# A change to a kernel

A Trainium2 kernel in Tile. Each change is traced through the code before it is run; then its result is given, and at the end why.

## The inputs

From the reference program:

~~~python
D_MODEL = 1024
BATCH = 1
SEQ = 1024
DEPTH = 1
CHUNK = 64
Q_BLOCK = 128
ATT_HEADS = 8
HEAD_DIM = 64
ATT_WIDTH = ATT_HEADS * HEAD_DIM
LRU_WIDTH = D_MODEL - ATT_WIDTH
LRU_BLOCKS = 8
LRU_BLOCK_DIM = LRU_WIDTH // LRU_BLOCKS
CONV_WIDTH = 4
LRU_C = 8.0
D_FF = -(-8 * D_MODEL // (3 * 256)) * 256
IN_WIDTH = 3 * ATT_WIDTH + ATT_HEADS + 2 * LRU_WIDTH
NORM_EPS = 1e-6
kernel_name = "hymba_fox_rglru_swiglu_layer"
_drawn_inputs = setup_inputs
def setup_inputs(seed: int = 0) -> dict:
    key = jax.random.key(seed)
    ks = jax.random.split(key, 20)
    f32 = jnp.float32
    nrm = lambda k, shape, s: jax.random.normal(k, shape, f32) * s
    x = jax.random.normal(ks[0], (BATCH, SEQ, D_MODEL), f32)
    norm1_g = 1.0 + nrm(ks[1], (DEPTH, D_MODEL), 0.02)
    w_in = nrm(ks[2], (DEPTH, D_MODEL, IN_WIDTH), D_MODEL ** -0.5)
    q_norm_g = 1.0 + nrm(ks[3], (DEPTH, HEAD_DIM), 0.02)
    k_norm_g = 1.0 + nrm(ks[4], (DEPTH, HEAD_DIM), 0.02)
    b_f = 2.0 + nrm(ks[5], (DEPTH, ATT_HEADS), 0.5)
    conv_w = nrm(ks[6], (DEPTH, CONV_WIDTH, LRU_WIDTH), CONV_WIDTH ** -0.5)
    conv_b = nrm(ks[7], (DEPTH, LRU_WIDTH), 0.01)
    w_a = nrm(ks[8], (DEPTH, LRU_BLOCKS, LRU_BLOCK_DIM, LRU_BLOCK_DIM), LRU_BLOCK_DIM ** -0.5)
    b_a = nrm(ks[9], (DEPTH, LRU_WIDTH), 0.01)
    w_x = nrm(ks[10], (DEPTH, LRU_BLOCKS, LRU_BLOCK_DIM, LRU_BLOCK_DIM), LRU_BLOCK_DIM ** -0.5)
    b_x = nrm(ks[11], (DEPTH, LRU_WIDTH), 0.01)
    ac = jax.random.uniform(ks[12], (DEPTH, LRU_WIDTH), f32, 0.9, 0.999)
    a0 = ac ** (1.0 / LRU_C)
    lam = jnp.log(a0) - jnp.log1p(-a0)
    attn_out_g = 1.0 + nrm(ks[13], (DEPTH, ATT_WIDTH), 0.02)
    lru_out_g = 1.0 + nrm(ks[14], (DEPTH, LRU_WIDTH), 0.02)
    w_out = nrm(ks[15], (DEPTH, D_MODEL, D_MODEL), D_MODEL ** -0.5)
    norm2_g = 1.0 + nrm(ks[16], (DEPTH, D_MODEL), 0.02)
    w_gate = nrm(ks[17], (DEPTH, D_MODEL, D_FF), D_MODEL ** -0.5)
    w_up = nrm(ks[18], (DEPTH, D_MODEL, D_FF), D_MODEL ** -0.5)
    w_down = nrm(ks[19], (DEPTH, D_FF, D_MODEL), D_FF ** -0.5)
    return {"x": x, "norm1_g": norm1_g, "w_in": w_in, "q_norm_g": q_norm_g,
            "k_norm_g": k_norm_g, "b_f": b_f, "conv_w": conv_w, "conv_b": conv_b,
            "w_a": w_a, "b_a": b_a, "w_x": w_x, "b_x": b_x, "lam": lam,
            "attn_out_g": attn_out_g, "lru_out_g": lru_out_g, "w_out": w_out,
            "norm2_g": norm2_g, "w_gate": w_gate, "w_up": w_up, "w_down": w_down}
def setup_inputs(seed=0):
    import zlib
    import numpy as np
    out = dict(_drawn_inputs(seed))
    spreads = {}
    factors = {'q_norm_g': 5.483,
     'k_norm_g': 6.994,
     'b_a': 21.635,
     'b_x': 8.0,
     'attn_out_g': 58.458,
     'lru_out_g': 66.734,
     'norm2_g': 14.359}
    for name, (base, spread) in spreads.items():
        noise = np.random.default_rng([zlib.crc32(name.encode()), seed]).standard_normal(out[name].shape)
        drawn = base * np.exp(spread * noise) if base else spread * noise
        out[name] = jnp.asarray(drawn.astype(out[name].dtype))
    for name, factor in factors.items():
        out[name] = (out[name] * factor).astype(out[name].dtype)
    return out
~~~

## The kernel

This version passes the check below. Parts that the changes do not touch are left out, as marked.

~~~python
import math
from contextlib import ExitStack
import concourse.bass as bass
import concourse.tile as tile
from concourse import mybir
from concourse.masks import make_identity
from concourse._compat import with_exitstack
F32 = mybir.dt.float32
F32R = mybir.dt.float32r
BF16 = mybir.dt.bfloat16
I32 = mybir.dt.int32
AF = mybir.ActivationFunctionType
# ... lines 13 to 16 left out
P = 128
S = 1024
D = 1024
H = 8
HD = 64
AW = 512
FF = 2816
NB = S // P
# ... lines 25 to 29 left out
def hymba_layer(ctx: ExitStack, tc: tile.TileContext, x, norm1_g, w_in, q_norm_g, k_norm_g, b_f,
# ... lines 31 to 36 left out
    cp = ctx.enter_context(tc.tile_pool(name="cp", bufs=1))
    sl = ctx.enter_context(tc.tile_pool(name="sl", bufs=1))
    dr = ctx.enter_context(tc.tile_pool(name="dr", bufs=1, space=DRAM))
    psp = ctx.enter_context(tc.tile_pool(name="psp", bufs=1, space=PSUM))
    def slot(tag, name, dt=F32, shape=(P, 1024)):
        return sl.tile(list(shape), dt, tag=tag, name=name)
    def big(tag, name, shape=(P, 4, 1024)):
        return sl.tile(list(shape), F32R, tag=tag, name=name)
    BANKS = {"st": 3, "o": 2, "mx": 2, "tr": 1}
    A4, B4 = ("st", "st", "st", "tr"), ("o", "o", "mx", "mx")
    def bank(tag, name):
        return psp.tile([P, 512], F32, tag=tag, name=name, bufs=BANKS[tag])
# ... lines 49 to 52 left out
    def split(src, h, l, gain=None):
        if gain is None:
            act.copy(out=h, in_=src)
            dve.tensor_sub(out=l, in0=src, in1=f32(h))
        else:
            act.activation(out=h, in_=src, func=AF.Copy, scale=gain)
            dve.scalar_tensor_tensor(out=l, in0=src, scalar=gain, in1=f32(h), op0=ALU.mult, op1=ALU.subtract)
# ... lines 60 to 71 left out
    def hs(half):
        return slice(half * 512, (half + 1) * 512)
    xt = [None] * NB
# ... lines 75 to 85 left out
    for half in range(2):
        pe.matmul(gps[half], ones1[0:1, :], grow[0:1, hs(half)], start=True, stop=True)
# ... lines 88 to 97 left out
    bft = cp.tile([P, H], F32, name="bft")
    nlc = cp.tile([P, 4], F32, name="nlc")
    rsR = cp.tile([P, NB], F32, name="rsR")
    rsA = cp.tile([P, NB], F32, name="rsA")
    ss1 = cp.tile([P, NB], F32, name="ss1")
    rs1 = cp.tile([P, NB], F32, name="rs1")
    ss2 = cp.tile([P, NB], F32, name="ss2")
    rs2 = cp.tile([P, NB], F32, name="rs2")
    fz = cp.tile([P, H, NB], F32, name="fz")
    Ag, Lg, CW, CB, BA, BX, LM, QG, KG = 0, 4, 8, 24, 28, 32, 36, 40, 41
    def col(i):
        return vcol[:, i:i + 1]
    fd = dr.tile([2, H, S], F32, name="fd")
    rd = dr.tile([H, S], F32, name="rd")
    x1d = dr.tile([S, D], F32, name="x1d")
    def small_constants():
# ... lines 114 to 118 left out
        for r0, n, src in ((Ag, 4, attn_out_g), (Lg, 4, lru_out_g), (CB, 4, conv_b), (BA, 4, b_a), (BX, 4, b_x), (LM, 4, lam)):
            sp.dma_start(out=vrow[r0:r0 + n, :], in_=src[0].rearrange("(t p) -> t p", p=P))
        sp.dma_start(out=vrow[CW:CW + 16, :], in_=conv_w[0].rearrange("j (t p) -> (j t) p", p=P))
        for r0, src in ((QG, q_norm_g), (KG, k_norm_g)):
            for o in range(2):
                sp.dma_start(out=vrow[r0:r0 + 1, o * HD:(o + 1) * HD], in_=src[0:1, :])
        sp.dma_start(out=bft, in_=b_f[0:1, :].broadcast_to([P, H]))
# ... lines 126 to 128 left out
        dve.tensor_scalar(out=vcol[:, QG:QG + 1], in0=vcol[:, QG:QG + 1], scalar1=1.0 / math.sqrt(HD), scalar2=None, op0=ALU.mult)
        lm = vcol[:, LM:LM + 4]
# ... lines 131 to 133 left out
        dve.scalar_tensor_tensor(out=e4, in0=lm, scalar=-1.0, in1=lm, op0=ALU.mult, op1=ALU.max)
        act.activation(out=e4, in_=e4, func=AF.Exp, scale=-1.0)
# ... lines 136 to 139 left out
        dve.tensor_scalar(out=d4, in0=lm, scalar1=-1.0, scalar2=0.0, op0=ALU.mult, op1=ALU.max)
# ... lines 141 to 151 left out
    def transposed_split(xn, b, dst):
        for kg in range(2):
            ps = any_bank(f"tp{b}_{kg}")
            for j in range(4):
                kc = kg * 4 + j
                pe.transpose(ps[:, j * P:(j + 1) * P], xn[:, kc * P:(kc + 1) * P], ident)
            h, l = dst(b, kg)
            split(ps.rearrange("p (k t) -> p k t", k=4), h, l)
# ... lines 160 to 162 left out
    hT = [(lambda kc: hA[:, kc], lambda kc: hB[kc // 4][:, kc % 4]),
          (lambda kc: hC[:, kc], lambda kc: hD[kc // 4][:, kc % 4])]
    def norm1_block(b):
        xn = slot("r%d" % (b % 2), f"xn{b}")
        act.activation(out=xn, in_=xt[b], func=AF.Square, accum_out=ss1[:, b:b + 1])
        rstd(rs1[:, b:b + 1], ss1[:, b:b + 1], D, neghalf[:, 0:1])
        if b == 0:
            for half in range(2):
                dve.scalar_tensor_tensor(out=xn[:, hs(half)], in0=xt[b][:, hs(half)], scalar=rs1[:, b:b + 1], in1=gps[half], op0=ALU.mult, op1=ALU.mult)
            for half in range(2):
                act.copy(out=gbc[:, hs(half)], in_=gps[half])
        else:
            dve.scalar_tensor_tensor(out=xn, in0=xt[b], scalar=rs1[:, b:b + 1], in1=gbc, op0=ALU.mult, op1=ALU.mult)
        ts = slice((b % 4) * P, (b % 4 + 1) * P)
        def dst(b, kg):
            if b < 4:
                return hA[:, kg * 4:kg * 4 + 4, ts], hB[kg][:, :, ts]
            return hC[:, kg * 4:kg * 4 + 4, ts], hD[kg][:, :, ts]
        transposed_split(xn, b, dst)
    VW = 65
    KA, QA, KB, QB = range(4)
    sets = [None, None]
    QM = [None, None]
    stage = {}
# ... lines 187 to 203 stand in the diff
        rows = slice(o * HD, (o + 1) * HD)
        for dst, src in ((QM[o][:HD, :], "qh"), (kbs[h % 3][:HD, :], "kh")):
            sp.dma_start(out=f32(dst), in_=f32(stage[src][rows, :]))
        sp.dma_start(out=f32(kbs[h % 3][65:67, :]), in_=fd[:, h, :])
    def load_rest(h):
        o, s = h % 2, sets[h % 2]
        rows = slice(o * HD, (o + 1) * HD)
        for dst, src in ((s[:HD, QA, :], "qh"), (s[:HD, KA, :], "kh"), (s[:HD, QB, :], "ql"), (s[HD:, KA, :], "kl"),
                         (s[HD:, QA, :], "qh")):
            sp.dma_start(out=f32(dst), in_=f32(stage[src][rows, :]))
    def max_steps(h):
        s, qm, kb = sets[h % 2], QM[h % 2], kbs[h % 3]
        nm = cp.tile([P, 16], F32, tag="nm", name=f"nm{h}", bufs=2)
        steps = []
        def mk_step(qb):
            def step():
                n = qb + 1
                for ch, (j0, j1) in enumerate([(0, min(n, 4))] + ([(4, n)] if n > 4 else [])):
                    nk = (j1 - j0) * P
                    ps = bank("mx", f"mx{h}_{qb}_{ch}")
                    w = max(nk, 256)
                    diag = j1 == n
                    pe.matmul(ps[:, :w], qm[:67, qb * P:(qb + 1) * P], kb[:67, j0 * P:j0 * P + w], start=True, stop=not diag)
                    if diag:
                        pe.matmul(ps[:, nk - P:nk], identb, mq, start=False, stop=True)
                    dve.tensor_reduce(out=nm[:, ch * 8 + qb:ch * 8 + qb + 1], in_=ps[:, :nk], axis=AX.X, op=ALU.max, negate=True)
            return step
        def rows(half):
            def step():
                if half:
                    dve.tensor_tensor(out=nm[:, 4:8], in0=nm[:, 4:8], in1=nm[:, 12:16], op=ALU.min)
                ps = bank("mx", f"mt{h}{half}")
                pe.transpose(ps[:4, :P], nm[:, 4 * half:4 * half + 4], ident)
                mr = cp.tile([4, P], F32R, tag="mr", name=f"mr{h}{half}", bufs=4)
# ... lines 238 to 248 stand in the diff
        rstd_newton(dst[:, b0:b1], ps[:, b0:b1], n, b1 - b0)
    with tc.tile_pool(name="pp", bufs=1) as pp:
        CH = {"g0": (2056, 256), "g1": (2312, 256), "x0": (1544, 256), "x1": (1800, 256), "k0": (512, 256), "k1": (768, 256),
              "q0": (0, 256), "q1": (256, 256), "v0": (1024, 256), "v1": (1280, 256)}
        ORDER = ["g0", "g1", "x0", "x1", "v0", "v1", "k0", "k1", "q0", "q1"]
        W = {}
        def load_w(c):
            c0, n = CH[c]
            q = []
            for kk in range(4):
                if c == "g1":
                    raw = slot("x%d" % kk, f"wr{c}_{kk}", F32, (P, 2, 264))
                elif c == "g0" and kk == 3:
                    raw = slot("s3", f"wr{c}_{kk}", F32, (P, 2, 264))
                else:
                    raw = pp.tile([P, 2, 264], F32, tag="wr", name=f"wr{c}_{kk}", bufs=3)
                rows = w_in[0, kk * 256:(kk + 1) * 256, :].rearrange("(k p) c -> p k c", p=P)
                sp.dma_start(out=raw[:, :, :n], in_=rows[:, :, c0:c0 + n])
                if c == "k0":
                    sp.dma_start(out=raw[:, :, 256:264], in_=rows[:, :, 1536:1544])
# ... lines 269 to 272 left out
                else:
                    h = pp.tile([P, 2, 264], F32R, tag="wh", name=f"wh{c}_{kk}", bufs=6)
                    l = pp.tile([P, 2, 264], F32R, tag="wl", name=f"wl{c}_{kk}", bufs=6)
                with tc.high_priority(offset=0 if c == "g0" else None):
                    split(raw[:, :, :w], h[:, :, :w], l[:, :, :w])
                q.append((h, l))
# ... lines 279 to 283 left out
        def proj_A(c, groups, evac, hooks=()):
            ps = [any_bank(f"pa{c}{t2}{t0}") for t2, t0, n in groups]
            for kc in range(KC):
                h, l = W[c][kc // 2]
                for g, (t2, t0, n) in enumerate(groups):
                    wh = h[:, kc % 2, t2 * P:(t2 + 1) * P]
                    wl = l[:, kc % 2, t2 * P:(t2 + 1) * P]
                    ts = slice(t0 % 512, t0 % 512 + n)
                    xh, xl = (f(kc)[:, ts] for f in hT[t0 // 512])
                    for m, (a, r) in enumerate(((wh, xh), (wh, xl), (wl, xh))):
                        pe.matmul(ps[g][:, :n], a, r, start=(kc == 0 and m == 0), stop=(kc == KC - 1 and m == 2))
                if kc % 2 and hooks:
                    hooks[kc // 2]()
            for g, (t2, t0, n) in enumerate(groups):
                evac(ps[g][:, :n], t2, slice(t0, t0 + n))
        def proj_B(c, blocks, n, evac, *tags, hooks=()):
            ps = [any_bank(f"pb{c}{b}", *tags) for b in blocks]
            for kc in range(KC):
                h, l = W[c][kc // 2]
                wh, wl = h[:, kc % 2, :n], l[:, kc % 2, :n]
                for g, b in enumerate(blocks):
                    ts = slice((b % 4) * P, (b % 4 + 1) * P)
                    xh, xl = hT[b // 4][0](kc)[:, ts], hT[b // 4][1](kc)[:, ts]
                    for m, (a, r) in enumerate(((xh, wh), (xl, wh), (xh, wl))):
                        pe.matmul(ps[g][:, :n], a, r, start=(kc == 0 and m == 0), stop=(kc == KC - 1 and m == 2))
                if kc % 2 and hooks:
                    hooks[kc // 2]()
# ... lines 311 to 318 left out
        for b in range(4, NB):
# ... lines 320 to 322 left out
            def f(ps, t2, ts):
                act.activation(out=G[2 * c + t2][:, ts], in_=ps, func=AF.Gelu_apprx_tanh)
            return f
        for pr in range(4):
            for c in (0, 1):
                proj_A("g%d" % c, [(0, pr * 256, 256), (1, pr * 256, 256)], evac_g(c))
                if pr < 3:
                    norm1_block(2 * pr + 2 + c)
            if pr == 1:
# ... lines 332 to 337 left out
        for g, src in ((0, w_a), (1, w_x)):
            for o in range(2):
                sp.dma_start(out=wgr[o * HD:(o + 1) * HD, g, :, o * HD:(o + 1) * HD],
                             in_=src[0].rearrange("(t two) d e -> two d t e", two=2)[o])
        split(wgr, wgh, wgl)
        sqR = cp.tile([P, S], F32, tag="sqacc", name="sqR")
# ... lines 344 to 347 left out
            def f(ps, t2, ts):
                act.copy(out=xr[2 * c + t2][:, ts], in_=ps)
            return f
        xcs = {}
        def lru_conv(t):
            xc = slot(("x0", "k0", "x0", "k2")[t], f"xc{t}")
            act.activation(out=xc, in_=xr[t], func=AF.Identity, scale=col(CW + 12 + t), bias=col(CB + t))
            for d in (1, 2, 3):
                dve.scalar_tensor_tensor(out=xc[:, d:], in0=xr[t][:, :S - d], scalar=col(CW + 4 * (3 - d) + t), in1=xc[:, d:], op0=ALU.mult, op1=ALU.add)
            xs = [slot(tag, f"xs{t}{half}", F32R, (P, 2, 512)) for half, tag in enumerate(("x1", "r%d" % t))]
            for half in range(2):
                split(xc[:, hs(half)], xs[half][:, 0], xs[half][:, 1])
            xcs[t] = xc, xs
        def lru_gates(t):
# ... lines 362 to 365 left out
            def piece(half, g, dst, bias):
                def f():
                    ps = bank(("tr", "mx")[g], f"lg{t}{half}{g}")
                    for m, (a, v) in enumerate(((wgh, 0), (wgh, 1), (wgl, 0))):
                        pe.matmul(ps, a[:, g, t, :], xss[half][:, v], start=(m == 0), stop=(m == 2))
                    act.activation(out=dst[:, hs(half)], in_=ps, func=AF.Sigmoid, bias=col(bias + t))
                return f
            return [piece(half, g, dst, bias) for half in range(2) for g, (dst, bias) in enumerate(((r, BA), (i, BX)))]
        def lru(t):
            xc, xss, r, i = xcs[t]
            e = pp.tile([P, S], F32, tag="sq", name=f"e{t}")
            w = slot("r%d" % t, f"w{t}")
            act.activation(out=e, in_=r, func=AF.Exp, scale=n2lc[:, t:t + 1], bias=lnhalf)
            act.activation(out=r, in_=r, func=AF.Tanh, scale=nlc[:, t:t + 1])
# ... lines 380 to 383 left out
            act.activation(out=r, in_=r, func=AF.Sqrt, scale=4.0)
# ... lines 385 to 389 left out
            if t == 0:
                act.activation(out=sqR, in_=r, func=AF.Square)
            else:
                act.activation(out=i, in_=r, func=AF.Square)
# ... lines 394 to 396 left out
            split(r, rech[t], recl[t], gain=col(Lg + t))
# ... lines 398 to 402 left out
            def f(ps, b):
                act.copy(out=vn[c][b // 4][:, b % 4, :], in_=ps[:, :256])
            return f
        def evac_qk(c, dst, nm):
            def f(ps, b):
                act.copy(out=dst[c][b // 4][:, b % 4, :], in_=ps[:, :256])
                if nm == "k" and c == 0:
                    act.copy(out=fz[:, :, b], in_=ps[:, 256:264])
                if b % 4 == 3:
                    o = dst[c][b // 4].rearrange("p b (h d) -> p (b h) d", d=HD)
                    if (nm, c, b) == ("q", 1, 7):
                        sq = cp.tile([P, 16, HD], F32, tag="sqacc", name="sqlast")
                    else:
                        sq = pp.tile([P, 16, HD], F32, tag="sq", name=f"sq{nm}{c}{b}")
                    act.activation(out=sq, in_=o, func=AF.Square)
                    rs = cp.tile([P, 16], F32, tag="rs", name=f"rs{nm}{c}{b}", bufs=2)
                    dve.reduce_sum(out=rs, in_=sq, axis=AX.X)
                    rstd_newton(rs, rs, HD, 16)
                    dve.tensor_mul(out=o, in0=o, in1=rs.unsqueeze(2).broadcast_to([P, 16, HD]))
            return f
        def alloc(dst, c, tag):
            for half in range(2):
                dst[c][half] = slot("%s%d" % (tag, 2 * c + half), f"{tag}n{c}{half}", F32, (P, 4, 256))
        def proj_vkq(c, dst, evac, n=256, mid=None, hooks=(), late=None):
            next_w(c)
            alloc(dst, int(c[1]), c[0])
            proj_B(c, range(4), n, evac, hooks=hooks)
            if c == "q1":
# ... lines 431 to 437 stand in the diff
                if mid:
                    mid()
                proj_B(c, range(4, NB), n, evac)
                if late:
                    late()
        def log_f():
            dve.tensor_add(out=fz, in0=fz, in1=bft.unsqueeze(2).broadcast_to([P, H, NB]))
            z = fz.rearrange("p h b -> p (h b)")
            ft_ = cp.tile([P, 64], F32, name="ft_")
            fe = cp.tile([P, 64], F32, name="fe")
            fp = cp.tile([P, 64], F32, name="fp")
            dve.scalar_tensor_tensor(out=ft_, in0=z, scalar=-1.0, in1=z, op0=ALU.mult, op1=ALU.max)
            act.activation(out=ft_, in_=ft_, func=AF.Tanh, scale=0.5)
            dve.tensor_scalar(out=fe, in0=ft_, scalar1=3.0, scalar2=None, op0=ALU.add)
# ... lines 452 to 458 left out
        def log_f2():
# ... lines 460 to 462 left out
            pool.memset(one8[:H], 1.0)
            for half in range(2):
                ps = bank("tr", f"fT{half}")
                for b in range(4):
                    pe.transpose(ps[:H, b * P:(b + 1) * P], fe.rearrange("p (h b) -> p b h", b=NB)[:, half * 4 + b, :], ident)
                dve.tensor_copy(out=nlf[:H, hs(half)], in_=ps[:H, :])
            nF = slot("x2", "nF")
            dve.tensor_tensor_scan(out=nF[:H], data0=one8[:H], data1=nlf[:H], initial=0.0, op0=ALU.mult, op1=ALU.add)
            Fh = slot("x3", "Fh", F32R)
            Fl = slot("x0", "Fl", F32R)
            split(nF[:H], Fh[:H], Fl[:H])
            sp.dma_start(out=fd[0], in_=f32(Fh[:H]))
            sp.dma_start(out=fd[1], in_=f32(Fl[:H]))
# ... lines 476 to 482 left out
        lru_conv(1)
        lru(0)
        proj_A("x1", [(1, 0, 512), (1, 512, 512)], evac_x(1))
        def lru_mid(t):
            def f():
                if t < 3:
                    lru_conv(t + 1)
                lru(t)
            return f
        for t, (c, dst, ev, n) in enumerate((("v0", vn, evac_v(0), 256), ("v1", vn, evac_v(1), 256), ("k0", kn, evac_qk(0, kn, "k"), 264))):
            proj_vkq(c, dst, ev, n, mid=lru_mid(t + 1), hooks=lru_gates(t + 1))
        fes = [None]
        def f1():
# ... lines 496 to 502 stand in the diff
            QM[0], QM[1] = qms[:, 0, :], qms[:, 1, :]
            for n in (KB, QB):
                pool.memset(f32(sets[0][64:67, n, :]), 1.0)
            pool.memset(f32(qms[64:67, 0:2, :]), 1.0)
            pool.memset(f32(qms[64:65, 0:2, :]), 0.0)
            kbs[0] = sets[0][:, KB, :]
            load_max(0)
            load_rest(0)
        proj_vkq("q1", qn, evac_qk(1, qn, "q"), mid=first_head)
    sets[1] = big("hC", "set1")
    for n in (KB, QB):
        pool.memset(f32(sets[1][64:67, n, :]), 1.0)
    kbs[1] = sets[1][:, KB, :]
    load_max(1)
# ... lines 517 to 519 left out
    atth = [None] * 4
    attl = [None] * 4
    az_stack = ExitStack()
    az = az_stack.enter_context(tc.tile_pool(name="az", bufs=1))
    kb2 = az.tile([P, S], F32R, name="kb2")
# ... lines 525 to 527 left out
    for i in range(2):
        vh = az.tile([P, NB + 1, VW], F32R, name=f"vh{i}")
        vl = az.tile([P, NB + 1, VW], F32R, name=f"vl{i}")
        for t_, c_ in ((vh, 1.0), (vl, 0.0)):
            pool.memset(f32(t_[:, :, HD:VW]), c_)
            pool.memset(f32(t_[:, NB, :HD]), 0.0)
        vsets.append((vh, vl))
    sqA = cp.tile([P, S], F32, tag="sqacc", name="sqA")
    def vprep(h):
        c, cc = h // 4, (h % 4) * HD
        vh, vl = vsets[h % 2]
        for half in range(2):
            src = vn[c][half][:, :, cc:cc + HD]
            h_, l_ = vh[:, half * 4:half * 4 + 4, :HD], vl[:, half * 4:half * 4 + 4, :HD]
            act.copy(out=h_, in_=src)
            pool.tensor_sub(out=l_, in0=src, in1=f32(h_))
    attr = [None] * 4
    dqs = [None] * 4
    nring = [0]
    def att_steps(h):
# ... lines 548 to 553 left out
        def mk_step(half, j):
            jmax = 4 * half + 3
            def scores():
                off = max(j - 4 * half, 0) * P
                m0 = off
                if off == 3 * P:
                    off = 2 * P
                qs = half * 512 + off
                N = 512 - off
                ps = bank("st", f"st{h}_{half}_{j}")
                diag = j >= 4 * half
                pe.matmul(ps[:, off:], s[:, KA, j * P:(j + 1) * P], s[:, QA, qs:qs + N], start=True, stop=False)
                pe.matmul(ps[:, off:], kb[:67, j * P:(j + 1) * P], s[:67, QB, qs:qs + N], start=False, stop=not diag)
                if diag:
                    pe.matmul(ps[:, off:m0 + P], identb, mk[:, 2 * P - (m0 + P - off):], start=False, stop=True)
                pt = az.tile([P, 512], F32, tag="pt", name=f"pt{h}_{half}_{j}", bufs=3)
                i = nring[0] % 4
# ... lines 571 to 577 stand in the diff
                dve.tensor_sub(out=pl[:, off:], in0=pt[:, off:], in1=f32(ph[:, off:]))
                state[half, j] = (off, ph, pl)
            def pv():
                off, ph, pl = state[half, j]
                if j == 0:
                    state[half] = bank("o", f"o{h}_{half}")
                ot = state[half]
                for m, (a, r) in enumerate(((vhf, ph), (vlf, ph), (vhf, pl))):
# ... lines 586 to 592 stand in the diff
                    if h == 7:
                        finish_half(half, oe)
                        return
                    sp.dma_start(out=attr[p][o * HD:(o + 1) * HD, hs(half)], in_=oe[:HD, :])
# ... lines 597 to 614 stand in the diff
        dve.reciprocal(out=dq, in_=dq)
        sp.dma_start(out=rd[2 * p + o0:2 * p + o1, :].rearrange("o (f p i) -> p (o f) i", f=2, i=4), in_=dq)
        rb = az.tile([P, S], F32, tag="rb", name=f"rb{p}")
# ... lines 618 to 626 stand in the diff
            attl[3] = slot("k3", "attl3", F32R)
        ps = bank("mx", f"den{half}")
        for j in range(4):
            pe.matmul(ps[:, j:j + 1], oe[HD:VW, j * P:(j + 1) * P], ones1[HD:VW, 0:1], start=True, stop=True)
        rc = dqs[3][:, 2 + half, :]
        dve.reciprocal(out=rc, in_=ps[:, :4])
        ps = bank("mx", f"rec{half}")
        for j in range(4):
            pe.matmul(ps[:HD, j * P:(j + 1) * P], rc[:, j:j + 1].broadcast_to([P, HD]), ident, start=True, stop=True)
        a = attr[3]
        dve.tensor_mul(out=a[HD:, hs(half)], in0=oe[:HD, :], in1=ps[:HD, :])
        rb = az.tile([P, S], F32, tag="rb", name=f"rbl{half}")
        split(a[:, hs(half)], atth[3][:, hs(half)], attl[3][:, hs(half)], gain=col(Ag + 3))
        act.activation(out=rb[:, 512:], in_=a[:, hs(half)], func=AF.Square)
        dve.tensor_add(out=sqA[:, hs(half)], in0=sqA[:, hs(half)], in1=rb[:, 512:])
    wr_tile = [None, None]
    def fill_load(c4):
        t = big("hF", f"worec{c4}", (P, 2, 4, 256))
        for k2 in (0, 2):
            raw = az.tile([P, 2, 256], F32, tag="wor", name=f"wor{c4}{k2}", bufs=2)
            sp.dma_start(out=raw, in_=w_out[0, (4 + k2) * P:(6 + k2) * P, c4 * 256:(c4 + 1) * 256].rearrange("(k p) c -> p k c", p=P))
            split(raw, t[:, 0, k2:k2 + 2, :], t[:, 1, k2:k2 + 2, :])
        wr_tile[0] = t
    def fill_unit(c4, b):
        cs = slice(c4 * 256, (c4 + 1) * 256)
        xp = az.tile([P, 256], F32, tag="xp", name=f"xp{c4}{b}", bufs=2)
        sp.dma_start(out=xp, in_=x[0, b * P:(b + 1) * P, cs])
        ps = bank("tr", f"fl{c4}{b}")
        t, n = wr_tile[0], 0
        for kc in range(4):
            ah, al = rech[kc][:, b * P:(b + 1) * P], recl[kc][:, b * P:(b + 1) * P]
            for a, r in ((ah, t[:, 0, kc, :]), (al, t[:, 0, kc, :]), (ah, t[:, 1, kc, :])):
                pe.matmul(ps[:, :256], a, r, start=(n == 0), stop=(n == 11))
                n += 1
        dve.scalar_tensor_tensor(out=xp, in0=ps[:, :256], scalar=rsR[:, b:b + 1], in1=xp, op0=ALU.mult, op1=ALU.add)
        sp.dma_start(out=x1d[b * P:(b + 1) * P, cs], in_=xp)
    fills = []
    for c4 in range(4):
        fills.append(lambda c4=c4: fill_load(c4))
# ... lines 666 to 674 stand in the diff
            if kc == 0:
                wr_tile[1] = big("hA", "wah")
            woa.append((wr_tile[1][:, kc, :], slot("x%d" % kc, f"wal{kc}", F32R)))
        h, l = woa[kc]
# ... lines 679 to 700 stand in the diff
            sc()
            pend.append(pv)
            if len(pend) > LAG[h]:
                pend.pop(0)()
            while ne < len(extra) and (ne + 1) * RATE[h] <= (i + 1) * len(extra):
                extra[ne]()
                ne += 1
            while fills and nf * len(steps) < (i + 1) * FILL[h]:
                fills.pop(0)()
                nf += 1
        if h + 2 < H:
            load_rest(h + 2)
        if h == 6:
            while fills:
                fills.pop(0)()
# ... lines 716 to 721 left out
    def mm_out(groups):
        for kc in range(4):
            wh, wl = woa[kc]
            for ps, b, half in groups:
                bh, bl = atth[kc][:, b * P:(b + 1) * P], attl[kc][:, b * P:(b + 1) * P]
                for m, (a, r) in enumerate(((bh, wh), (bl, wh), (bh, wl))):
                    pe.matmul(ps, a, r[:, hs(half)], start=(kc == 0 and m == 0), stop=(kc == 3 and m == 2))
    az_stack.close()
    NPR = NFT // 2
    gz = ctx.enter_context(tc.tile_pool(name="gz", bufs=1))
# ... lines 732 to 747 left out
    def load_raw(nm, n):
        src = w_gate if nm == "g" else w_up
        for j in range(2):
            raw = slot("v%d" % (2 * (nm == "u") + j), f"{nm}raw{n}{j}", F32, (P, 4, 256))
            sp.dma_start(out=raw, in_=src[0, j * 512:(j + 1) * 512, n * 256:(n + 1) * 256].rearrange("(k p) c -> p k c", p=P))
# ... lines 753 to 755 left out
    def op_tiles(name):
        return (gz.tile([P, 4, P], F32R, tag="ah", name=name + "h", bufs=7),
                gz.tile([P, 4, P], F32R, tag="al", name=name + "l", bufs=7))
    def make_op(src, name):
        h, l = op_tiles(name)
        split(src, h, l)
        return h, l
    gd = dr.tile([NFT, P, S], F32, name="gd")
# ... lines 764 to 766 left out
    def spill(n, i):
        f, g = 2 * n + i, gts[n][i]
        sp.dma_start(out=gd[f], in_=g)
        if f < ND:
            s3 = tz.tile([P, 512], F32, tag="s3", name=f"s3_{f}", bufs=2)
            dve.tensor_sub(out=s3, in0=g[:, :512], in1=g[:, 512:])
            sp.dma_start(out=sd[f], in_=s3)
    def product(ps, ops, bb, first, last):
        ah, al = ops
        m = 0
        for k in range(4):
            for a, b in ((ah, bb[0]), (ah, bb[1]), (al, bb[0])):
                pe.matmul(ps, a[:, k, :], chunk(b, k), start=first and m == 0, stop=last and m == 11)
                m += 1
    def classic(nm, i, half, ops):
# ... lines 782 to 784 left out
        g = gts[0][i][:, hs(half)]
# ... lines 786 to 791 left out
        for nm in "gu":
            for j in range(2):
                ops0[nm, i, j] = make_op(blk(nm, i, j), f"c{nm}{i}{j}")
    with tc.tile_pool(name="nz", bufs=1) as nz:
        g2 = nz.tile([P, D], F32, name="g2")
        sp.dma_start(out=g2, in_=norm2_g[0:1, :].broadcast_to([P, D]))
        for b in range(4, NB):
            sp.dma_start(out=x1[b], in_=x1d[b * P:(b + 1) * P, :])
        x2d = dr.tile([S, D], F32, name="x2d")
        def norm2_block(b):
            xn = nz.tile([P, D], F32, tag="xn", name=f"x2n{b}", bufs=1)
            act.activation(out=xn, in_=x1[b], func=AF.Square, accum_out=ss2[:, b:b + 1])
# ... lines 804 to 806 left out
            for kg in range(4):
                ps = any_bank(f"t2{b}{kg}", A4)
                for j in range(2):
                    kc = kg * 2 + j
                    pe.transpose(ps[:, j * P:(j + 1) * P], xn[:, kc * P:(kc + 1) * P], ident)
                h, l = (t[kg % 2][:, :, ts] for t in B[kg // 2, b // 4])
                split(ps[:, :256].rearrange("p (k t) -> p k t", k=2), h, l)
        for b0, nb in ((0, 2), (2, 1), (3, 1), (4, 1), (5, 1), (6, 1), (7, 1)):
            groups = [(any_bank(f"wa{b}{half}", B4), b, half) for b in range(b0, b0 + nb) for half in range(2)]
            mm_out(groups)
            if b0 in (0, 3):
                sumsq_to_rstd(sqA, rsA, AW, bank("tr", f"ssA{b0}"), *((0, 4) if b0 == 0 else (4, 8)))
            for ps, b, half in groups:
                dve.scalar_tensor_tensor(out=x1[b][:, hs(half)], in0=ps, scalar=rsA[:, b:b + 1], in1=x1[b][:, hs(half)], op0=ALU.mult, op1=ALU.add)
# ... lines 821 to 830 left out
        seq = ("o1 g00 N7 tc0 t30 rw t31 g10 t32 g11 tc1 g01 u00 tc2 t33 mk0 u01 mk1 "
               "mk2 sp0 tc3 t41 t43 t42 mk3 u10 mk4 s33 t40 u11 s32 sp1 s30 s31 mk5 mk6").split()
# ... lines 833 to 836 left out
    tz = ctx.enter_context(tc.tile_pool(name="tz", bufs=1))
    def temp(name):
        return tz.tile([P, 512], F32, tag="sf", name=name, bufs=4)
    ND = NFT // 2
    TD = {"T1": 0, "T3": 1, "T4": 2, "T2": 3}
# ... lines 842 to 844 left out
    def load_wd(f):
        wds[f] = wd = tz.tile([P, 4, 512], F32, tag="wd", name=f"wd{f}", bufs=1)
        for i in range(2):
            rows = slice((ND * i + f) * P, (ND * i + f + 1) * P)
            sp.dma_start(out=wd[:, 2 * i:2 * i + 2, :], in_=w_down[0, rows, :].rearrange("p (j c) -> p j c", j=2))
# ... lines 850 to 869 left out
    def t_chain(k):
# ... lines 871 to 873 left out
        split(t1, *ck(T1, k))
        if k % 2 == 0:
            sums["4"] = cp.tile([P, S], F32, tag="sqacc", name=f"t4_{k}")
        t4 = sums["4"][:, hs(k % 2)]
        minus_sum(pool, ck(B21, k), t2, t4)
        split(t2, *ck(T2, k))
        sums[4, k] = t4
    def t_4(k):
        split(sums[4, k], *ck(T4, k))
    def t_3(k):
        if k % 2 == 0:
            sums["3"] = slot(("x2", "x3")[k // 2], f"t3_{k}")
        t3 = sums["3"][:, hs(k % 2)]
        minus(pool, ck(B22, k), ck(B12, k), t3)
        sums[3, k] = t3
    def split_3(k):
        split(sums[3, k], *ck(T3, k))
    class Step:
        def __init__(self, nm, n):
            self.nm, self.n, self.ops, self.S = nm, n, {}, None
        def sums(self):
# ... lines 895 to 897 left out
            s1, s2, s3, s4_ = (s4(temp(f"S{i}{nm}{n}")) for i in range(1, 5))
# ... lines 899 to 902 left out
            self.S = s1, s2, s3, s4_
        def make(self, i):
# ... lines 905 to 907 left out
            src = (lambda: blk(nm, 0, 0), lambda: blk(nm, 0, 1), lambda: self.S[1], lambda: self.S[0],
                   lambda: self.S[3], lambda: self.S[2], lambda: blk(nm, 1, 1))[i]()
            self.ops[i] = make_op(src, f"a{nm}{self.n}{i}")
        def run(self, after):
# ... lines 912 to 918 left out
            G = {(i, j): gts[n][i][:, hs(j)] for i in range(2) for j in range(2)}
# ... lines 920 to 951 left out
    for q in seq[i7 + 1:]:
# ... lines 953 to 956 left out
        elif q == "rw":
            load_raw("g", 1)
            load_raw("u", 1)
            steps = [Step(nm, n) for n in range(1, NPR) for nm in "gu"]
        elif q[:2] == "mk":
            steps[0].make(int(q[2]))
# ... lines 963 to 966 left out
    held = {}
# ... lines 968 to 977 left out
    def load_d(nm, k0, pl):
        held[nm, k0] = pl
        i, j = int(nm[1]) - 1, int(nm[-1]) - 1
        while pl:
# ... lines 982 to 985 left out
            if nm in TD:
                src = td[k0:k0 + m, :, TD[nm], :].rearrange("f p c -> p f c")
            elif nm == "S3":
                src = sd[k0:k0 + m].rearrange("f p t -> p f t")
            elif nm[0] == "A":
                f0 = ND * j + k0
                src = gd[f0:f0 + m, :, hs(i)].rearrange("f p t -> p f t")
            else:
                f0 = ND * i + k0
                src = w_down[0, f0 * P:(f0 + m) * P, hs(j)].rearrange("(f p) c -> p f c", p=P)
            sp.dma_start(out=u[:, m0:m0 + m, :], in_=src)
# ... lines 997 to 1006 left out
        if nm not in SUMS:
            return raw[nm, k]
        if (nm, k) not in sum_d:
# ... lines 1010 to 1018 left out
    def operand(n, i):
        if n < len(dsteps):
            h, l = (t.rearrange("p k c -> p (k c)") for t in op_tiles(f"d{n}{i}"))
            split(src_d[n][i], h, l)
            ops_d[n, i] = h, l
    x2t = {}
    def load_x2(i, j, pl):
        x2t[i, j] = pl
        for b in range(4):
            sp.dma_start(out=at(pl, b), in_=x2d[(4 * i + b) * P:(4 * i + b + 1) * P, hs(j)])
    def write(i, j, b, src):
        sp.dma_start(out=out[0, (4 * i + b) * P:(4 * i + b + 1) * P, hs(j)], in_=src)
# ... lines 1031 to 1056 left out
    for k, st in enumerate(steps):
        def after(i):
# ... lines 1059 to 1063 left out
            if k + 1 < len(steps):
                steps[k + 1].make(i)
# ... lines 1066 to 1098 left out
    for n, (nm, a_, b_, pos) in enumerate(dsteps):
# ... lines 1100 to 1106 left out
        for to, k0, of, m0 in NEXT.get((nm, pos), ()):
# ... lines 1108 to 1145 left out
        (ah, al), (bh, bl) = ops_d.pop((n, 0)), ops_d.pop((n, 1))
# ... lines 1147 to 1163 left out
def kernel(**inputs):
# ... lines 1165 to 1171 left out
    for name in _INS:
        a = _np.ascontiguousarray(inputs[name])
        arrays[f"in_{name}_dram"] = a
        args.append(nc.dram_tensor(f"in_{name}_dram", a.shape, _mybir.dt.from_np(a.dtype), kind="ExternalInput").ap())
    for i, (shape, dtype) in enumerate(_OUTS):
        dt = _mybir.dt.from_np(_np.dtype(dtype))
        args.append(nc.dram_tensor(f"out_{i}_dram", shape, dt, kind="ExternalOutput").ap())
# ... lines 1179 to 1182 left out
~~~

## The check

Each version is built for the chip and then run in the instruction-level simulator with its race detector on. The run must end, and the outputs must be finite and agree with the reference within bounds. A version can fail by a data race, a semaphore race, a deadlock, NaN or inf, wrong values, a read of memory that it has not written, or a refusal by the build. The simulator fills memory that was never written with NaN and refuses most reads of bytes that still belong to an earlier tile. Tile gives a tile its slot at its first write; tiles of one tag take their slots in the order in which the code first writes them, while other ready work may be reordered; a deadlock over slots is found when the kernel is built.

## Change 1, to the kernel above

~~~diff
--- before.py
+++ after.py
@@ -187,17 +187,21 @@
     qn = [[None] * 2 for _ in range(2)]
     kn = [[None] * 2 for _ in range(2)]
     vn = [[None] * 2 for _ in range(2)]
-    def prep(p):
+    def prep_steps(p):
         c, cc = p // 2, (p % 2) * P
+        steps = []
         for nm, src, g, th, tl in (("k", kn, KG, "x0", "x1"), ("q", qn, QG, "x2", "x3")):
-            h = slot(th, f"{nm}h{p}", F32R)
-            l = slot(tl, f"{nm}l{p}", F32R)
-            for half in range(2):
+            def piece(half, nm=nm, src=src, g=g, th=th, tl=tl):
+                if half == 0:
+                    stage[nm + "h"] = slot(th, f"{nm}h{p}", F32R)
+                    stage[nm + "l"] = slot(tl, f"{nm}l{p}", F32R)
+                h, l = stage[nm + "h"], stage[nm + "l"]
                 ps = bank("st" if p == 0 and half else "tr", f"tr{p}{nm}{half}")
                 for b in range(4):
                     pe.transpose(ps[:, b * P:(b + 1) * P], src[c][half][:, b, cc:cc + P], ident)
                 split(ps, h[:, hs(half)], l[:, hs(half)], gain=col(g))
-            stage[nm + "h"], stage[nm + "l"] = h, l
+            steps += [lambda half=half, f=piece: f(half) for half in range(2)]
+        return steps
     kbs = [None] * 3
     def load_max(h):
         p, o = h // 2, h % 2
@@ -238,11 +242,8 @@
                 act.copy(out=mr, in_=ps[:4, :P])
                 sp.dma_start(out=f32(s[64:65, QB, hs(half)]), in_=f32(mr))
             return step
-        for half in range(2):
-            for qb in range(4 * half, 4 * half + 4):
-                steps.append(mk_step(qb))
-            steps.append(rows(half))
-        return steps
+        m = [mk_step(qb) for qb in range(NB)]
+        return m[:5] + [rows(0)] + m[5:], rows(1)
     def sumsq_to_rstd(sq, dst, n, ps, b0=0, b1=NB):
         for b in range(b0, b1):
             pe.matmul(ps[:, b:b + 1], sq[:, b * P:(b + 1) * P], ones1[:, 0:1], start=True, stop=True)
@@ -431,7 +432,8 @@
                 mid()
                 sumsq_to_rstd(sqR, rsR, AW, bank("tr", "ssR"))
                 proj_B(c, (4, 5), n, evac, ("st", "st", "o", "o"))
-                for s in max_steps(0):
+                first, last_row = max_steps(0)
+                for s in first + [last_row]:
                     s()
                 proj_B(c, (6, 7), n, evac, ("st", "st", "o", "o"))
             else:
@@ -496,7 +498,8 @@
             fes[0] = log_f()
         proj_vkq("k1", kn, evac_qk(1, kn, "k"), mid=f1)
         proj_vkq("q0", qn, evac_qk(0, qn, "q"), mid=log_f2)
-        prep(0)
+        for f in prep_steps(0):
+            f()
         def first_head():
             sets[0] = big("hA", "set0")
             qms = big("hB", "qms", (P, 2, 1024))
@@ -571,7 +574,7 @@
                 nring[0] += 1
                 ph, pl = ringh[:, i, :], ringl[:, i, :]
                 act.activation(out=pt[:, off:], in_=ps[:, off:], func=AF.Exp)
-                if nring[0] % 2:
+                if nring[0] % 4:
                     act.copy(out=ph[:, off:], in_=pt[:, off:])
                 else:
                     dve.tensor_copy(out=ph[:, off:], in_=pt[:, off:])
@@ -586,7 +589,7 @@
                     pe.matmul(ot[:, off:], a[:, j * VW:j * VW + P], r[:, off:], start=(j == 0 and m == 0), stop=(j == jmax and m == 2))
                 if j == jmax:
                     if o == 0 and half == 0:
-                        attr[p] = az.tile([P, S], F32, tag="attr", name=f"attr{p}")
+                        attr[p] = az.tile([P, S], F32, tag="attr", name=f"attr{p}", bufs=2)
                         dqs[p] = cp.tile([P, 4, 4], F32, tag="dq", name=f"dq{p}", bufs=2)
                     oe = az.tile([VW, 512], F32, tag="oe", name=f"oe{h}{half}", bufs=2)
                     act.copy(out=oe, in_=ot[:VW, :])
@@ -597,18 +600,24 @@
                     sp.dma_start(out=dqs[p][:, 2 * o + half, :], in_=oe[HD:VW, :])
             return scores, pv
         return [mk_step(half, j) for half in range(2) for j in range(4 * half + 4)]
-    def finish_pair(p):
-        rb = spread(p, (0, 1))
+    def finish_steps(p):
         a = attr[p]
-        atth[p] = slot("q%d" % p, f"atth{p}", F32R)
-        attl[p] = slot("k%d" % p, f"attl{p}", F32R)
-        pool.tensor_mul(out=a, in0=a, in1=rb)
-        split(a, atth[p], attl[p], gain=col(Ag + p))
-        if p == 0:
-            act.activation(out=sqA, in_=a, func=AF.Square)
-        else:
-            act.activation(out=rb, in_=a, func=AF.Square)
-            pool.tensor_add(out=sqA, in0=sqA, in1=rb)
+        u = {}
+        def start():
+            u["rb"] = spread(p, (0, 1))
+            atth[p] = slot("q%d" % p, f"atth{p}", F32R)
+            attl[p] = slot("k%d" % p, f"attl{p}", F32R)
+        def scale(half):
+            dve.tensor_mul(out=a[:, hs(half)], in0=a[:, hs(half)], in1=u["rb"][:, hs(half)])
+        def parts(half):
+            split(a[:, hs(half)], atth[p][:, hs(half)], attl[p][:, hs(half)], gain=col(Ag + p))
+        def square(half):
+            if p == 0:
+                act.activation(out=sqA[:, hs(half)], in_=a[:, hs(half)], func=AF.Square)
+            else:
+                act.activation(out=u["rb"][:, hs(half)], in_=a[:, hs(half)], func=AF.Square)
+                dve.tensor_add(out=sqA[:, hs(half)], in0=sqA[:, hs(half)], in1=u["rb"][:, hs(half)])
+        return [start] + [lambda f=f, half=half: f(half) for f in (scale, parts, square) for half in range(2)]
     def spread(p, heads):
         o0, o1 = heads[0], heads[-1] + 1
         dq = dqs[p][:, 2 * o0:2 * o1, :]
@@ -618,9 +627,11 @@
         for o in heads:
             sp.dma_start(out=rb[o * HD:(o + 1) * HD, :], in_=rd[2 * p + o:2 * p + o + 1, :].broadcast_to([HD, S]))
         return rb
-    def finish_6():
-        rb = spread(3, (0,))
-        pool.tensor_mul(out=attr[3][:HD, :], in0=attr[3][:HD, :], in1=rb[:HD, :])
+    rb6 = []
+    def finish_6a():
+        rb6.append(spread(3, (0,)))
+    def finish_6b():
+        dve.tensor_mul(out=attr[3][:HD, :], in0=attr[3][:HD, :], in1=rb6[0][:HD, :])
     def finish_half(half, oe):
         if atth[3] is None:
             atth[3] = slot("q3", "atth3", F32R)
@@ -666,9 +677,7 @@
         fills += [lambda c4=c4, b=b: fill_unit(c4, b) for b in range(NB)]
     FILL = (4, 8, 4, 6, 6, 1, 3, 9)
     LAG = (3, 3, 2, 3, 2, 3, 3, 2)
-    RATE = (9, 12, 10, 10, 8, 9, 9, 12)
-    VP = (1, 3, 10, 6, 5, 6, 6, 1)
-    FIN = (3, 11, 10, 11, 8, 7, 3, 2)
+    RATE = (9, 12, 12, 10, 12, 9, 11, 12)
     woa = []
     def load_wa(kc, half):
         if half == 0:
@@ -679,22 +688,32 @@
         raw = az.tile([P, 512], F32, tag="wor", name=f"woa{kc}{half}", bufs=2)
         sp.dma_start(out=raw, in_=w_out[0, kc * P:(kc + 1) * P, hs(half)])
         split(raw, h[:, hs(half)], l[:, hs(half)])
+    rest_row = []
+    def others(h):
+        row = [rest_row.pop()] if rest_row else []
+        if h == 7:
+            wa = [lambda kc=kc, half=half: load_wa(kc, half) for kc in range(4) for half in range(2)]
+            return row + wa[:2] + [finish_6a] + wa[2:4] + [finish_6b] + wa[4:]
+        m, last_row = max_steps(h + 1)
+        rest_row.append(last_row)
+        v = [lambda: vprep(h + 1)]
+        lm = [lambda: load_max(h + 2)] if h < 6 else []
+        pr = prep_steps(h // 2 + 1) if h % 2 == 0 and h < 6 else []
+        if h == 0:
+            return pr[:2] + v + pr[2:] + lm + m
+        if h % 2:
+            return row + lm + m[:3] + v + m[3:]
+        f = finish_steps(h // 2 - 1)
+        e = row + pr + lm + m[:1]
+        if h == 6:
+            e += m[1:3]
+            m = m[2:]
+        e += f[:1] + m[1:3] + v + m[3:4] + f[1:2] + m[4:5] + f[2:3] + m[5:6] + f[3:4]
+        return e + [x for y in zip(f[4:], m[6:]) for x in y] + f[4 + len(m[6:]):] + m[6 + len(f[4:]):]
     vprep(0)
     pend = []
     for h in range(H):
-        extra = []
-        if h % 2 == 0 and h + 2 < H:
-            extra.append(lambda: prep(h // 2 + 1))
-        if h + 2 < H:
-            extra.append(lambda: load_max(h + 2))
-        if h + 1 < H:
-            extra += max_steps(h + 1)
-            extra.insert(VP[h], lambda: vprep(h + 1))
-        if h >= 2 and h % 2 == 0:
-            extra.insert(FIN[h], lambda: finish_pair(h // 2 - 1))
-        if h == 7:
-            extra += [lambda kc=kc, half=half: load_wa(kc, half) for kc in range(4) for half in range(2)]
-            extra.insert(3, finish_6)
+        extra = others(h)
         steps = att_steps(h)
         ne = nf = 0
         for i, (sc, pv) in enumerate(steps):
~~~

### Trace

1. The hunks, in order.
 - `prep` becomes `prep_steps`: four closures per pair, on slots x0..x3 and banks "tr"/"st".
 - `max_steps` returns nine steps plus `rows(1)` separately. `rows(0)` now follows qb 4 (tag "mx", `nm`, row 64 of QB).
 - The `q1` branch and `prep_steps(0)` call sites run the lists.
 - `nring[0] % 4` moves more `ph` copies to ScalarE.
 - Tag "attr" gets `bufs=2`.
 - `finish_pair` becomes seven steps, with products on VectorE (tags rb, attr, q, k, sqacc).
 - `finish_6` splits into 6a (the loads into `rb`) and 6b (the multiply).
 - RATE changes; VP and FIN go.
 - `others(h)` builds the extra lists, with `rest_row` carrying `rows(1)` to the next head.

2. `prep_steps`. Do late-bound names break the closures? `piece(half, nm=nm, src=src, g=g, th=th, tl=tl)` and `lambda half=half, f=piece` bind at definition. Half 0 sets `stage[nm + "h"]` before half 1 reads it. For h = 0 the list `pr[:2] + v + pr[2:] + lm + m` puts all four pieces before `load_max(2)`, and `vprep` does not read `stage`. For h = 2 and 4, `row + pr + lm` keeps the same order. The old x0..x3 contents are last read by `load_rest(h + 1)`, called before head h starts, so each slot's release precedes the new first write. Closed.

3. `max_steps`. `rows(0)` transposes `nm[:, 0:4]`, which qb 0..3 write; it sits after qb 4. `rows(1)` uses columns 4:8 and 12:16, complete after qb 7. Deferred to the next head, is it in time for the half-1 scores, which start at i = 4? It is extra number 1. In head 1, 1*12 <= 12*(0+1), so i = 0. In head 7, 1*12 <= 11*(i+1) gives i = 1. Heads 2 to 6 run it at i = 0. Row 64, columns 512 onward, is therefore written before `s[:67, QB, qs:qs + N]` reads it at i = 4. `nm` has two buffers and its late read precedes the tile after next. Closed.

4. `load_max(h + 2)` overwrites `QM[h % 2]` and `kbs[(h + 2) % 3]`. The deferred row reads only `nm`. `kbs[(h + 2) % 3]` is `kbs[(h - 1) % 3]`, last read by the scores of head h - 1, all written earlier. Closed by `return m[:5] + [rows(0)] + m[5:], rows(1)`.

5. Index lists in `others`. At h = 2: row, four pieces, lm, m0, f0, m1, m2, v, m3, f1, m4, f2, m5, f3, then f4 m6 f5 m7 f6 m8, which is 23 entries with none lost. At h = 6, `m = m[2:]` turns the later `m[1:3]` into the original m3, m4; the zip leaves f4 m8 f5 f6. That makes 18 entries, each once.

6. When do the PV steps run? `pend.append(pv)` is followed by `if len(pend) > LAG[h]: pend.pop(0)()`, one pop per trip. Head 0 fills it to 3. At head 2, with LAG 2, the length goes 3, 4, 3, so it stays at 3 from then on. Head h - 1's last PV is popped at i = 2 of head h. At h = 2, f0 is extra number 8: 8*12 <= 23*(i+1) gives i = 4, after i = 2. At h = 6, f0 is number 5: 5*11 <= 18*(i+1) gives i = 3. So `spread` reads `dqs` after its last DMA is written. Closed.

7. "attr". `attr[p]` is first written at i = 6 of head 2p, while the finish steps of pair p - 1 run to i = 11. One slot would hold the new tile back; `bufs=2` separates them. It costs 4096 more bytes per partition; several tiles of pool `cp`, open at the same time, are in left-out lines, so the total cannot be formed. `atth`/`attl` of pairs 0, 1, 2 take q0/k0, q1/k1, q2/k2, whose last readers are pieces of `prep_steps(1)`, `(1)` and `(3)`, all earlier. Closed, space apart.

8. `dve.tensor_mul(out=a..., in0=a..., in1=u["rb"]...)`: all SBUF, starting at partition 0, same quadrant, so legal for VectorE. The copy of `ph` on ScalarE is SBUF to SBUF, and `ph` is written before `pl` reads it.

9. Head 7. The list is `row + wa[:2] + [finish_6a] + wa[2:4] + [finish_6b] + wa[4:]`, so 1 + 8 + 2 = 11 entries with RATE 12. Entries done by the end of trip i number floor(11*(i+1)/12): 0, 1, 2, 3, 4, 5, 6, 7 for i = 0..7. 6a is number 4, at i = 4; 6b is number 7, at i = 7. The PV of step 3 (half 0, j = 3 = jmax) is popped at i = 6, since three PVs of head 6 go at i = 0..2. That PV calls `finish_half(0, oe)`. Does `finish_half(0)` therefore come before 6b?

10. It does. In the old version the list was eight `load_wa` with `finish_6` inserted at index 3: number 4 of 9, 4*12 <= 9*(i+1), i = 5. That was one trip before `finish_half(0)` at i = 6. The new 6b lands one trip after it.

11. What `finish_half(0)` touches: `split(a[:, hs(half)], ...)` reads all 128 partitions of `attr[3]`, including the head 6 rows `[:HD]` not yet divided by their sums. On data alone this would give wrong values in tokens 0..511.

12. The slots of "rb" come first. `rb = az.tile([P, S], F32, tag="rb", name=f"rb{p}")` in `spread` and `rb = az.tile([P, S], F32, tag="rb", name=f"rbl{half}")` in `finish_half` share one tag, and the pool is `tc.tile_pool(name="az", bufs=1)`; neither passes `bufs`. So there is one slot.
 - rb3 takes it at i = 4, through 6a's DMA.
 - rbl0's first write is `act.activation(out=rb[:, 512:], in_=a[:, hs(half)], func=AF.Square)` at i = 6. It must wait for rb3's release.
 - rb3's release waits for all its accessors, and the last is 6b: `in1=rb6[0][:HD, :]`, at i = 7.
 - 6b writes `attr[3][:HD, :]`, columns 0..1023, which overlaps columns 0..511 that the split and the Square read at i = 6. Write after read holds 6b behind that Square.

13. Can reordering break this? The Square waits for the slot, the slot for 6b, and 6b for the Square. Hoisting 6b ahead would break the write-after-read edge, and no second "rb" slot exists. In the old order, `finish_6` held both the write and the last read of rb3 at i = 5, so the slot was free at i = 6. Earlier uses of "rb" close: rb0, rb1 and rb2 live within heads 2, 4 and 6, ending with f6 at the latest, by i = 11.

14. Remaining: `load_wa(0, 0)` takes "hA" at i = 2 of head 7, after head 6's scores, the last readers of set0. The x slots are free after `load_rest(7)`. The "wor" tiles are used in order. These close.

15. Weighing: the cycle in steps 12 and 13 is certain on every schedule and is met when slots are assigned, at the build. The wrong values of step 11 are never reached. The unformed space total of step 7 is only possible. The forecast is a deadlock over the single "rb" slot between `finish_6b` and `finish_half(0)`.

Verdict before the run: it deadlocks (chance of passing: 3 in 100).

### Result

The version deadlocked.

~~~text
DeadlockException: Deadlock detected!
Tile rbl0_5311 (needed by I-5314, InstActivation from kernel.py::651) is waiting for a slot of tag 'rb' of pool 'az' (bufs=1); all of that tag's slots are held by rb3_5268.
Tile graw00_5781 (needed by I-5782, InstDMACopy from kernel.py::771) is waiting for a slot of tag 'v0' of pool 'sl' (bufs=1); all of that tag's slots are held by x1_0_5183.
Tile graw01_5783 (needed by I-5784, InstDMACopy from kernel.py::771) is waiting for a slot of tag 'v1' of pool 'sl' (bufs=1); all of that tag's slots are held by x1_1_5184.
Tile uraw00_5785 (needed by I-5786, InstDMACopy from kernel.py::771) is waiting for a slot of tag 'v2' of pool 'sl' (bufs=1); all of that tag's slots are held by x1_2_5185.
Tile uraw01_5787 (needed by I-5788, InstDMACopy from kernel.py::771) is waiting for a slot of tag 'v3' of pool 'sl' (bufs=1); all of that tag's slots are held by x1_3_5186.
Tile wa20_5523 (needed by I-5525, InstMatmult from kernel.py::747) is waiting for a slot of tag 'o' of pool 'psp' (bufs=2); all of that tag's slots are held by wa00_5448, wa11_5451.
Tile wa21_5524 (needed by I-5528, InstMatmult from kernel.py::747) is waiting for a slot of tag 'mx' of pool 'psp' (bufs=2); all of that tag's slots are held by wa01_5449, wa10_5450.
If the tiles on a line above must be live at the same time, raise bufs= for their tag or give some of them another tag.
  line 1198, in kernel: with _tile.TileContext(nc) as tc:
~~~

## Trying a fix

Step 12 found this: `rbl0_5311`, needed by I-5314, `finish_half`'s Square at line 651, waits for the single "rb" slot held by `rb3_5268`, whose last reader `finish_6b` comes later. The v, o and mx lines look like followers. `finish_6b` must precede trip 6.

~~~diff
--- before.py
+++ after.py
@@ -694,5 +694,5 @@
         if h == 7:
             wa = [lambda kc=kc, half=half: load_wa(kc, half) for kc in range(4) for half in range(2)]
-            return row + wa[:2] + [finish_6a] + wa[2:4] + [finish_6b] + wa[4:]
+            return row + wa[:1] + [finish_6a] + wa[1:2] + [finish_6b] + wa[2:]
         m, last_row = max_steps(h + 1)
         rest_row.append(last_row)
~~~

With 11 entries at RATE 12, `finish_6a` is number 3, at i = 3, after head 6's last PV at i = 2. `finish_6b` is number 5, at i = 5, before `finish_half(0)` at i = 6. This frees "rb" and divides head 6's rows before the split. No tile is added and `load_wa` keeps its order. The remaining risk is the space for the second "attr" buffer or a fault in left-out lines; a pass is likely. Chance of passing: 90 in 100.

The patched version passed the check.

The pass confirms that the patch cures the deadlock and that the values agree; the patched version was not run on a chip. The whole change is kept. One `load_wa` call, not two, now stands between `finish_6a` and `finish_6b`, and three `load_wa` calls move one entry later. The patched version builds with no edit to the v, o and mx tags, which bears out that those lines were followers.

## Why change 1 failed

Deciding rule, from the message and Tile's slot rule: a tile of a one-slot tag cannot be written until the last access of the holder, so that access must not depend on work that waits for the new tile. Before the change, `finish_6` was one entry, so the load and the multiply could not be paced apart. A separate tag for `rbl` alone would, by the code, have left `finish_half(0)` reading undivided rows of head 6 (not run).

On a chip. The build stops while the instructions are being ordered, so no program exists and nothing reaches a chip.

The trace in hindsight. The trace's forecast was right; steps 9 and 12 decided it, with step 13 closing the way out by reordering. The recounts of steps 3, 6, 9 and 10 hold. One detail of step 7 is false: at h = 6 the finish steps of pair 2 end at i = 10, not i = 11, since entry 18 of 18 meets 18*11 <= 18*(i+1) there; nothing rests on it. Step 7 left the space total open; the patched version keeps `bufs=2` for "attr", adds no tile and passes, so that doubt is settled. The wrong values of step 11 do not arise in the patched version, where `finish_6b` runs at i = 5.

To carry over. When a step is split into a load and a later use and paced through a list, recompute the trip of the use, and compare it with the first write of the next tile that needs its slot (with one slot, the next tile of the tag) and with the next reader of the data it updates.
